# A change to a kernel

A Trainium2 kernel in Tile. Each change is traced through the code before it is run; then its result is given, and at the end why.

## The inputs

From the reference program:

~~~python
D_MODEL = 2048
BATCH = 1
SEQ = 256
DEPTH = 1
D_MIX = D_MODEL
DA_WIDTH = D_MIX // 2
DA_HEADS = 8
DA_HEAD_V = DA_WIDTH // DA_HEADS
DA_HEAD_QK = DA_HEAD_V // 2
GLA_WIDTH = D_MIX - DA_WIDTH
GLA_HEADS = 4
GLA_KEY_DIM = GLA_WIDTH // 2
GLA_HEAD_K = GLA_KEY_DIM // GLA_HEADS
GLA_HEAD_V = GLA_WIDTH // GLA_HEADS
GLA_GATE_RANK = 16
GLA_GATE_NORMALIZER = 16.0
GLA_CHUNK = 64
Q_BLOCK = 128
D_FF = ((8 * D_MODEL // 3 + 255) // 256) * 256
CONV_WIDTH = 3
NORM_EPS = 1e-6
N_MOD = 6
PROJ_SIZES = (DA_WIDTH, DA_WIDTH, DA_WIDTH,
              GLA_KEY_DIM, GLA_KEY_DIM, GLA_WIDTH,
              GLA_WIDTH, GLA_GATE_RANK)
N_PROJ = sum(PROJ_SIZES)
PROJ_SPLITS = tuple(int(s) for s in np.cumsum(PROJ_SIZES)[:-1])
kernel_name = "hybrid_diffattn_gla_convffn_adaln"
_drawn_inputs = setup_inputs
def setup_inputs(seed: int = 0) -> dict:
    key = jax.random.key(seed)
    ks = jax.random.split(key, 20)
    n = jax.random.normal
    f = jnp.float32
    return {
        "x": n(ks[0], (BATCH, SEQ, D_MODEL), f),
        "c": n(ks[1], (BATCH, D_MODEL), f),
        "w_ada": n(ks[2], (DEPTH, D_MODEL, N_MOD * D_MODEL), f) * D_MODEL ** -0.5,
        "b_ada": n(ks[3], (DEPTH, N_MOD * D_MODEL), f) * 0.02,
        "g_mix_norm": 1.0 + 0.02 * n(ks[4], (DEPTH, D_MODEL), f),
        "w_in": n(ks[5], (DEPTH, D_MODEL, N_PROJ), f) * D_MODEL ** -0.5,
        "diff_lambda": 0.1 * n(ks[6], (DEPTH, 4, DA_HEAD_QK), f),
        "g_diff_subln": 1.0 + 0.02 * n(ks[7], (DEPTH, DA_HEAD_V), f),
        "w_gk_up": n(ks[8], (DEPTH, GLA_GATE_RANK, GLA_KEY_DIM), f) * GLA_GATE_RANK ** -0.5,
        "b_gk": 0.02 * n(ks[9], (DEPTH, GLA_KEY_DIM), f),
        "g_gla_norm": 1.0 + 0.02 * n(ks[10], (DEPTH, GLA_HEAD_V), f),
        "w_o": n(ks[11], (DEPTH, D_MIX, D_MODEL), f) * D_MIX ** -0.5,
        "g_ffn_norm": 1.0 + 0.02 * n(ks[12], (DEPTH, D_MODEL), f),
        "w_up": n(ks[13], (DEPTH, D_MODEL, 2 * D_FF), f) * D_MODEL ** -0.5,
        "w_conv": n(ks[14], (DEPTH, CONV_WIDTH, D_FF), f) * CONV_WIDTH ** -0.5,
        "b_conv": 0.02 * n(ks[15], (DEPTH, D_FF), f),
        "w_down": n(ks[16], (DEPTH, D_FF, D_MODEL), f) * D_FF ** -0.5,
        "g_final": 1.0 + 0.02 * n(ks[17], (D_MODEL,), f),
    }
def setup_inputs(seed=0):
    import zlib
    import numpy as np
    out = dict(_drawn_inputs(seed))
    spreads = {}
    factors = {'g_mix_norm': 4.398,
     'g_diff_subln': 62.624,
     'b_gk': 23.42,
     'g_gla_norm': 31.189,
     'g_ffn_norm': 13.275,
     'b_conv': 21.309,
     'g_final': 23.784}
    for name, (base, spread) in spreads.items():
        noise = np.random.default_rng([zlib.crc32(name.encode()), seed]).standard_normal(out[name].shape)
        drawn = base * np.exp(spread * noise) if base else spread * noise
        out[name] = __import__('jax').numpy.asarray(drawn.astype(out[name].dtype))
    for name, factor in factors.items():
        out[name] = (out[name] * factor).astype(out[name].dtype)
    return out
~~~

## The kernel

This version passes the check below. Parts that the changes do not touch are left out, as marked.

~~~python
import math
from contextlib import ExitStack
import concourse.bass as bass
from concourse import mybir
from concourse._compat import with_exitstack
F32 = mybir.dt.float32
F32R = mybir.dt.float32r
BF16 = mybir.dt.bfloat16
U8 = mybir.dt.uint8
AF = mybir.ActivationFunctionType
ALU = mybir.AluOpType
AX = mybir.AxisListType
P = 128
T = 256
NTB = T // P
D = 2048
KT = D // P
KGROUPS = (2, 4, 4, 6)
DA_HEADS = 8
GLA_HEADS = 4
D_FF = 5632
NCH = D_FF // 512
FT = D_FF // P
EPS = 1e-6
DA_SCALE = 64 ** -0.5
GLA_SCALE = 128 ** -0.5
LAM_INIT = 0.8 - 0.6 * math.exp(-0.3 * 0)
NLEV = 7
R_K, R_LAST, R_LATER, R_WO, R_SP, R_UP = 1.2, 0.8, 0.5, 0.5, 1.0, 0.2
F_GLA, F_DA0, F_DA1 = 1.8, 1.5, 1.6
TAIL_O = 0
UGROUPS = (4, 4, 8)
NSP = 7
NK = 9
FIRST_PE = (1, 3, 15)
C_DQ, C_DK, C_DV, C_GQ, C_GK, C_GV, C_GG, C_LOW = 0, 1024, 2048, 3072, 3584, 4096, 5120, 6144
@with_exitstack
def tile_decoder_layer(
    ctx: ExitStack, tc, x, c, w_ada, b_ada, g_mix_norm, w_in, diff_lambda, g_diff_subln,
    w_gk_up, b_gk, g_gla_norm, w_o, g_ffn_norm, w_up, w_conv, b_conv, w_down, g_final, out,
):
    nc = tc.nc
    PSUM = bass.MemoryType.PSUM
    V, A, G, PE = nc.vector, nc.scalar, nc.gpsimd, nc.tensor
    const = ctx.enter_context(tc.tile_pool(name="const", bufs=1))
    xpool = ctx.enter_context(tc.tile_pool(name="xpool", bufs=1))
    accp = ctx.enter_context(tc.tile_pool(name="accp", bufs=2))
    stage = ctx.enter_context(tc.tile_pool(name="stage", bufs=1))
    ktp = ctx.enter_context(tc.tile_pool(name="ktp", bufs=8))
    RAW, WH, WL = 5, 3, 3
# ... lines 51 to 54 left out
    w_down_v = w_down[0].rearrange("(kt p) n -> p kt n", p=P)
    def kt_tile(name):
        return ktp.tile([P, 2, 2, T], F32R, tag="kt", name=name)
    bg, credit, rate = [], [0.0], [0.0]
    fg, fcredit, frate = [], [0.0], [0.0]
    def fstep():
        while fg:
            if next(fg[0], "end") != "end":
                return
            fg.pop(0)
    def fdrain():
        while fg:
            fstep()
    def step():
        while bg:
            if next(bg[0][1], "end") != "end":
                return
            bg.pop(0)
    def drain(name):
        while any(n == name for n, _ in bg):
            step()
    def load_unit(view, kt, c0):
        credit[0] += rate[0]
        while credit[0] >= 1.0:
            credit[0] -= 1.0
            step()
        fcredit[0] = fcredit[0] + frate[0] if fg else 0.0
        while fcredit[0] >= 1.0:
            fcredit[0] -= 1.0
            fstep()
        raw = stage.tile([P, 2, 512], F32, tag="raw", name="raw", bufs=RAW)
        nc.sync.dma_start(out=raw, in_=view[:, kt:kt + 2, c0:c0 + 512])
        h = stage.tile([P, 2, 512], F32R, tag="wh", name="wh", bufs=WH)
        l = stage.tile([P, 2, 512], F32R, tag="wl", name="wl", bufs=WL)
        A.activation(h, raw, AF.Copy)
        V.tensor_tensor(l, raw, h, op=ALU.subtract)
        return h, l
    def b_block(ps, view, c0, kts, xt, first, last, done=None, tail=0):
        units = kts[::2]
        groups = [[kt] for kt in units[:len(units) - tail]] + ([units[-tail:]] if tail else [])
        for gi, group in enumerate(groups):
            ws = [(kt, *load_unit(view, kt, c0)) for kt in group]
            seq = [(kt, h, l, j, m) for kt, h, l in ws for j in range(2) for m in range(4)]
            if len(group) > 1:
                seq.sort(key=lambda x: x[4] // 2)
            for kt, h, l, j, m in seq:
                k = kt + j
                ms = slice(m * P, (m + 1) * P)
                for i, (w, xx) in enumerate(((h, 0), (h, 1), (l, 0))):
                    PE.matmul(
                        ps[:, m * T:(m + 1) * T], w[:, j, ms], xt[k][:, xx, :],
                        start=(first and k == kts[0] and m % 2 == 0 and i == 0),
                        stop=(last and k == kts[-1] and m % 2 == 1 and i == 2),
                        skip_group_check=True,
                    )
                if done and k == kts[-1] and m % 2:
                    done(m - 1)
                    done(m)
    def a_block(ps, view, c0, kts, xt, first, last, tbs=(0, 1)):
        for kt in kts[::2]:
            h, l = load_unit(view, kt, c0)
            for j in range(2):
                k = kt + j
                for tb in tbs:
                    tsl = slice(tb * P, (tb + 1) * P)
                    for i, (w, xx) in enumerate(((h, 0), (l, 0), (h, 1))):
                        PE.matmul(
                            ps[:, tb * 512:(tb + 1) * 512], xt[k][:, xx, tsl], w[:, j, :],
                            start=(first and k == kts[0] and i == 0),
                            stop=(last and k == kts[-1] and i == 2),
                            skip_group_check=True,
                        )
    ident = const.tile([P, P], F32, name="ident")
    G.memset(ident, 0.0)
    G.affine_select(out=ident, in_=ident, compare_op=ALU.not_equal, fill=1.0, base=0,
                    pattern=[[-1, P]], channel_multiplier=1)
    ones = const.tile([P, P], F32, name="ones")
    V.memset(ones, 1.0)
    EPSN = {P: 0, T: 1, D: 2}
    epsn = const.tile([P, 3], F32, name="epsn")
    for n, i in EPSN.items():
        V.memset(epsn[:, i:i + 1], n * EPS)
    def exp_ln_tables():
        tc.keep_in_program_order(A.preload_act_table_set("natural_log_exp_and_others"))
    def rsqrt_m2(dst, src, n, t):
        A.activation(dst, src, AF.Ln, bias=epsn[:, EPSN[n]:EPSN[n] + 1])
        A.activation(dst, dst, AF.Exp, scale=-0.5)
        V.tensor_tensor(t, dst, dst, op=ALU.mult)
        V.scalar_tensor_tensor(t, src, n * EPS, t, op0=ALU.add, op1=ALU.mult)
        V.scalar_tensor_tensor(dst, t, -3.0, dst, op0=ALU.add, op1=ALU.mult)
    vecs = [c[0], g_mix_norm[0], g_ffn_norm[0]]
    cols = const.tile([P, 3 * KT], F32, name="cols")
    bcol = const.tile([P, 6 * KT], F32, name="bcol")
    nconv = const.tile([P, 4, FT], F32, name="nconv")
    xT = xpool.tile([P, KT, T], F32, name="xT")
    s2 = const.tile([P, KT], F32, name="s2")
    sh2 = const.tile([P, KT], F32, name="sh2")
    gt1 = const.tile([P, KT], F32, name="gt1")
    gt2 = const.tile([P, KT], F32, name="gt2")
    w_ada4 = w_ada_v.rearrange("p kt (s n) -> p kt s n", n=D)
    CK, GM, GF = 0, KT, 2 * KT
    def ada_gen(segs, width, c0, finish, psp, on_pe=()):
        n = width * len(segs)
        per = 1024 // n
        acc = accp.tile([P, n], F32, tag="acc", name="acc")
        ps, began = None, False
        n_end = sum(k in on_pe for k in (KT - 2, KT - 1)) // 2 * 2
        if on_pe:
            ps = psp().tile([P, 512], F32, tag="ms", name="ps_mod")
        def columns(src, col):
            for i in range(n // P):
                PE.matmul(ps[:, i:i + 1], src[:, i * P:(i + 1) * P], col, start=(not began and i == 0),
                          stop=False, skip_group_check=True)
        for kt in range(0, KT, per):
            raw = stage.tile([P, per, n], F32, tag="raw", name="raw_a", bufs=RAW)
# ... lines 170 to 185 left out
            if kt + per == KT - n_end or kt + per == KT and not n_end:
                if not on_pe:
                    ps = psp().tile([P, 512], F32, tag="ms", name="ps_mod")
# ... lines 189 to 192 left out
    def mod_cols(s_out, sh_out, seg, g_off, k0, n):
        def finish(ps):
            a, b = k0, k0 + n
            V.tensor_tensor(sh_out[:, a:b], ps[:, 0:n], bcol[:, seg * KT + a:seg * KT + b], op=ALU.add)
            V.tensor_tensor(s_out[:, a:b], ps[:, n:2 * n],
                            bcol[:, (seg + 1) * KT + a:(seg + 1) * KT + b], op=ALU.add)
            V.scalar_tensor_tensor(s_out[:, a:b], s_out[:, a:b], 1.0, cols[:, g_off + a:g_off + b],
                                   op0=ALU.add, op1=ALU.mult)
        return finish
    def gate_cols(dst, seg, hf):
        def finish(ps):
            V.tensor_tensor(dst[:, hf * 8:(hf + 1) * 8], ps[:, 0:8],
                            bcol[:, seg * KT + hf * 8:seg * KT + (hf + 1) * 8], op=ALU.add)
        return finish
    def norm_T(tmp, rst, s_col, sh_col, k0, name, gran):
        res = kt_tile(name)
        val = tmp.tile([P, 2, T], F32, tag="xv", name="xv", bufs=2)
        for j in range(0, 2, gran):
            js = slice(j, j + gran)
            V.tensor_tensor(val[:, js], xT[:, k0 + j:k0 + j + gran],
                            rst.unsqueeze(1).to_broadcast([P, gran, T]), op=ALU.mult)
            for i in range(j, j + gran):
                k = k0 + i
                A.activation(val[:, i], val[:, i], AF.Identity, scale=s_col[:, k:k + 1], bias=sh_col[:, k:k + 1])
            A.activation(res[:, 0, js], val[:, js], AF.Copy)
            V.tensor_tensor(res[:, 1, js], val[:, js], res[:, 0, js], op=ALU.subtract)
        return [res[:, :, i] for i in range(2)]
    p1 = ExitStack()
    c1 = p1.enter_context(tc.tile_pool(name="c1", bufs=1))
    prj = p1.enter_context(tc.tile_pool(name="prj", bufs=1))
    t1 = p1.enter_context(tc.tile_pool(name="t1", bufs=1))
    psm = p1.enter_context(tc.tile_pool(name="psm", bufs=2, space=PSUM))
    pss = p1.enter_context(tc.tile_pool(name="pss", bufs=4, space=PSUM))
    tc.keep_in_program_order(A.preload_act_table_set("silu_and_others"))
    colst = t1.tile([3 * KT, P], F32, tag="w4", name="colst", bufs=3)
    bst = t1.tile([6 * KT, P], F32, tag="w4", name="bst", bufs=3)
    for i, v in enumerate(vecs):
        (nc.sync, nc.scalar, nc.scalar)[i].dma_start(
            out=colst[i * KT:(i + 1) * KT], in_=v.rearrange("(r p) -> r p", p=P))
    nc.scalar.dma_start(out=bst, in_=b_ada[0].rearrange("(r p) -> r p", p=P))
    ps = pss.tile([P, 512], F32, tag="ms", name="ps_cols")
    PE.transpose(ps[:, 0:3 * KT], colst, ident[0:3 * KT, 0:3 * KT])
    V.tensor_copy(cols, ps[:, 0:3 * KT])
    A.activation(cols[:, CK:CK + KT], cols[:, CK:CK + KT], AF.Silu)
    exp_ln_tables()
    V.tensor_scalar(cols[:, GM:GM + 2 * KT], cols[:, GM:GM + 2 * KT], -0.5 * math.sqrt(D), None, op0=ALU.mult)
    ps = pss.tile([P, 512], F32, tag="ms", name="ps_bcol")
    PE.transpose(ps[:, 0:6 * KT], bst, ident[0:6 * KT, 0:6 * KT])
    A.activation(bcol, ps[:, 0:6 * KT], AF.Copy)
    xtok = [[ktp.tile([P, D // 2], F32, tag="kt", name=f"xtok{tb}{hf}") for hf in range(2)] for tb in range(NTB)]
    for tb in range(NTB):
        for hf in range(2):
            nc.scalar.dma_start(out=xtok[tb][hf], in_=x[0, tb * P:(tb + 1) * P, hf * 1024:(hf + 1) * 1024])
    s1 = c1.tile([P, KT], F32, name="s1")
    sh1 = c1.tile([P, KT], F32, name="sh1")
    causal = c1.tile([P, NTB, T], BF16, name="causal")
    wlowh = c1.tile([P, KT, 16], F32R, name="wlowh")
    wlowl = c1.tile([P, KT, 16], F32R, name="wlowl")
    gdiff = c1.tile([P, P], F32, name="gdiff")
    ggla = c1.tile([P, T], F32, name="ggla")
    lam2 = c1.tile([P, 2], F32, name="lam2")
    neglam = c1.tile([P, 1], F32, name="neglam")
    identh = c1.tile([P, DA_HEADS, P], BF16, name="identh")
    cmat = c1.tile([P, NLEV + 2, P], F32R, name="cmat")
    masks = c1.tile([P, NLEV, P], U8, name="masks")
    lowT = c1.tile([32, T], F32, name="lowT")
    def setup_consts():
        dlam = t1.tile([P, 6, 64], F32, tag="w4", name="dlam", bufs=3)
        dl2 = dlam[:, 4:6]
        wlow = t1.tile([P, KT, 16], F32, tag="w4", name="wlow", bufs=3)
        cz = t1.tile([P, NTB, T], F32, tag="w4", name="cz", bufs=3)
        nc.scalar.dma_start(out=wlow, in_=w_in_v[:, :, C_LOW:C_LOW + 16])
        nc.scalar.dma_start(out=gdiff, in_=g_diff_subln[0].partition_broadcast(P))
        nc.scalar.dma_start(out=ggla, in_=g_gla_norm[0].partition_broadcast(P))
        nc.scalar.dma_start(out=dlam[:, 0:4], in_=diff_lambda[0].partition_broadcast(P))
        A.activation(wlowh, wlow, AF.Copy)
        V.tensor_tensor(wlowl, wlow, wlowh, op=ALU.subtract)
        V.tensor_scalar(gdiff, gdiff, -0.5 * (1.0 - LAM_INIT) * math.sqrt(P), None, op0=ALU.mult)
        V.tensor_scalar(ggla, ggla, -0.5 * GLA_SCALE * math.sqrt(T), None, op0=ALU.mult)
        G.memset(lowT, 1.0)
        V.tensor_tensor(dl2, dlam[:, 0:4:2], dlam[:, 1:4:2], op=ALU.mult)
        V.tensor_reduce(lam2, dl2, axis=AX.X, op=ALU.add)
        A.activation(lam2, lam2, AF.Exp)
        V.tensor_tensor(neglam, lam2[:, 1:2], lam2[:, 0:1], op=ALU.subtract)
        V.tensor_scalar(neglam, neglam, -LAM_INIT, None, op0=ALU.add)
        for tb in range(NTB):
            G.iota(cz[:, tb], pattern=[[1, T]], base=-tb * P, channel_multiplier=-1,
                   allow_small_or_imprecise_dtypes=True)
            G.affine_select(out=cz[:, tb], in_=cz[:, tb], compare_op=ALU.is_ge, fill=-1e30,
                            base=tb * P, pattern=[[-1, T]], channel_multiplier=1)
        V.tensor_copy(causal, cz)
        for h in range(DA_HEADS):
            V.tensor_scalar(identh[:, h], ident, 2.0 ** -(h + 1) / DA_SCALE, None, op0=ALU.mult)
        for l in range(NLEV + 2):
            cf = t1.tile([P, P], F32, tag="w4", name="cf", bufs=3)
            G.memset(cf, 1.0)
            if l < NLEV:
                h = 1 << l
                nb = P // (2 * h)
                v = cf.rearrange("p (n two h) -> p n two h", two=2, h=h)
                f, s = v[:, :, 0, :], v[:, :, 1, :]
# ... lines 294 to 308 left out
        for l in range(NLEV):
            h = 1 << l
            nb = P // (2 * h)
            mf = t1.tile([P, P], F32, tag="w4", name="mf", bufs=3)
# ... lines 313 to 315 left out
            G.affine_select(out=s, in_=s, compare_op=ALU.is_ge, fill=0.0, base=0,
                            pattern=[[-2 * h, nb], [0, h]], channel_multiplier=1)
            G.affine_select(out=s, in_=s, compare_op=ALU.is_ge, fill=0.0, base=h - 1,
                            pattern=[[2 * h, nb], [0, h]], channel_multiplier=-1)
            V.tensor_copy(masks[:, l], mf)
    BLOCKS = [
        ("gk", C_GK, True), ("gq", C_GQ, True), ("gv0", C_GV, False), ("gv1", C_GV + 512, False),
        ("gg0", C_GG, False), ("gg1", C_GG + 512, False),
        ("dq0", C_DQ, True), ("dk0", C_DK, True), ("dv0", C_DV, False),
        ("dq1", C_DQ + 512, True), ("dk1", C_DK + 512, True), ("dv1", C_DV + 512, False),
    ]
    BLOCKS, LATER = BLOCKS[:NK], BLOCKS[NK:]
    pj = {n: prj.tile([P, 1024], F32, name=f"pj_{n}") for n, _, _ in BLOCKS}
    def silu_gates():
        for hp in range(2):
            A.activation(pj[f"gg{hp}"], pj[f"gg{hp}"], AF.Silu)
        exp_ln_tables()
        for hp in range(2):
            gv = pj[f"gg{hp}"].rearrange("p (a b) -> p a b", b=T)
            V.tensor_tensor(gv, gv, ggla.unsqueeze(1).to_broadcast([P, 4, T]), op=ALU.mult)
    lsh = c1.tile([P, NTB, 512], F32R, name="lsh")
    lsl = c1.tile([P, NTB, 512], F32R, name="lsl")
    def log_decay():
        wgk = t1.tile([32, 512], F32, tag="w4", name="wgk", bufs=3)
        G.memset(wgk, 0.0)
        nc.scalar.dma_start(out=wgk[0:16], in_=w_gk_up[0])
        nc.scalar.dma_start(out=wgk[16:17], in_=b_gk[0:1, :])
        for tb in range(NTB):
            ps = pss.tile([P, 512], F32, tag="ms", name="ps_z")
            PE.matmul(ps, lowT[:, tb * P:(tb + 1) * P], wgk, start=True, stop=True)
            e = t1.tile([P, 512], F32, tag="w4", name="lse", bufs=3)
            m = t1.tile([P, 512], F32, tag="w4", name="lsm", bufs=3)
            A.activation(e, ps, AF.Abs)
            V.tensor_scalar(m, ps, 0.0, None, op0=ALU.min)
            A.activation(e, e, AF.Exp, scale=-1.0)
            A.activation(e, e, AF.Ln, bias=1.0)
            V.tensor_tensor(m, m, e, op=ALU.subtract)
            A.activation(lsh[:, tb], m, AF.Copy)
            V.tensor_tensor(lsl[:, tb], m, lsh[:, tb], op=ALU.subtract)
    def finish_T(ps, dst, xi):
        n = ps.shape[1] // T
        pv = ps.rearrange("p (n t) -> p n t", t=T)
        A.activation(dst[:, 0, xi:xi + n], pv, AF.Copy)
        V.tensor_tensor(dst[:, 1, xi:xi + n], pv, dst[:, 0, xi:xi + n], op=ALU.subtract)
    Ws, gates_ready = {}, []
    def gla_a(hd):
        hp, hh = hd // 2, hd % 2
        if hd % 2 == 0:
            W = [t1.tile([P, 4, NTB, P], F32, tag=f"W{i}", name=f"W{i}") for i in range(2)]
        else:
            W = [prj.tile([P, 4, NTB, P], F32, tag=f"pj_{n}", name=f"W_{n}") for n in ("dk1", "dv1")]
        hsl = slice(hd * P, (hd + 1) * P)
        for tb in range(NTB):
            for half in range(2):
                ps = pss.tile([P, 512], F32, tag="ms", name="ps_e")
# ... lines 371 to 390 left out
        for tb, src in ((0, kv), (1, qv)):
# ... lines 392 to 394 left out
    def gla_b(hd):
        W = Ws[hd]
# ... lines 397 to 399 left out
        at = t1.tile([P, 3, P], F32, tag="at", name="at", bufs=2)
        a01 = at[:, 0:2]
        for e in range(0, NLEV + 1, 2):
            ps = pss.tile([P, 512], F32, tag="ms", name="ps_a")
# ... lines 404 to 417 left out
        pc = pss.tile([P, 512], F32, tag="ms", name="ps_c")
# ... lines 419 to 421 left out
        po = pss.tile([P, 512], F32, tag="ms", name="ps_o")
# ... lines 423 to 427 left out
        ss, rr, rt = (t1.tile([P, NTB], F32, tag=f"ogs{i}", name=f"ogs{i}", bufs=2) for i in range(3))
        sq = t1.tile([P, T], F32, tag="ogq", name="ogq", bufs=2)
        for tb in range(NTB):
# ... lines 431 to 436 left out
        for tb in range(NTB):
# ... lines 438 to 440 left out
    def gla_T(hd):
        hp, hh = hd // 2, hd % 2
        mixT[4 + hd] = kt_tile(f"mixT{4 + hd}")
        pt = pss.tile([P, 512], F32, tag="ms", name="ps_t")
        for i in range(2):
            for tb in range(NTB):
                c0 = tb * 512 + hh * T + i * P
                PE.transpose(pt[:, i * T + tb * P:i * T + (tb + 1) * P], pj[f"gg{hp}"][:, c0:c0 + P], ident)
        finish_T(pt, mixT[4 + hd], 0)
    da_st = {}
    def da_a(h):
        b, hb = h // 4, h % 4
        q, k = pj[f"dq{b}"], pj[f"dk{b}"]
        st = t1.tile([P, NTB, 8], F32, tag="st", name="st", bufs=3)
        pt = prj.tile([P, NTB, 2, T], F32, tag=("pj_gv0", "pj_gv1")[h % 2], name="pt")
        ps = [pss.tile([P, 512], F32, tag="ms", name=f"ps_s{m}") for m in range(2)]
# ... lines 457 to 475 left out
    def da_b(h):
# ... lines 477 to 479 left out
        pd_ps = pss.tile([P, 512], F32, tag="ms", name="ps_pd")
        V.reciprocal(st[:, :, 4:6], st[:, :, 2:4])
        V.scalar_tensor_tensor(st[:, :, 6:7], st[:, :, 5:6], neglam[:, 0:1], st[:, :, 2:3],
                               op0=ALU.mult, op1=ALU.mult)
        for tb in range(NTB):
            n = (tb + 1) * P
            V.scalar_tensor_tensor(ptile[:, tb, 0, 0:n], ptile[:, tb, 1, 0:n], st[:, tb, 6:7],
                                   ptile[:, tb, 0, 0:n], op0=ALU.mult, op1=ALU.add)
        for i, (tb, kb) in enumerate(((0, 0), (1, 0), (1, 1))):
            PE.transpose(pd_ps[:, i * P:(i + 1) * P], ptile[:, tb, 0, kb * P:(kb + 1) * P], ident)
        pdT = t1.tile([P, 3, P], F32, tag="at", name="pdT", bufs=2)
        A.activation(pdT, pd_ps[:, 0:384].rearrange("p (a b) -> p a b", b=P), AF.Copy)
        yield
        po = pss.tile([P, 512], F32, tag="ms", name="ps_od")
        v0, v1 = (v[:, tb * 512 + hb * P:tb * 512 + (hb + 1) * P] for tb in range(2))
        PE.matmul(po[:, 0:P], pdT[:, 0], v0, start=True, stop=True, skip_group_check=True)
        PE.matmul(po[:, P:2 * P], pdT[:, 1], v0, start=False, stop=False, skip_group_check=True)
        PE.matmul(po[:, P:2 * P], pdT[:, 2], v1, start=False, stop=True, skip_group_check=True)
        yield
        o = pj[f"dq{b}"][:, hb * T:(hb + 1) * T].rearrange("p (t n) -> p t n", t=NTB)
        sq = t1.tile([P, P], F32, tag="odq", name="odq", bufs=1)
        ss, rr, rt = (t1.tile([P, NTB], F32, tag=f"ods{i}", name=f"ods{i}", bufs=2) for i in range(3))
        for tb in range(NTB):
            A.activation(sq, po[:, tb * P:(tb + 1) * P], AF.Square, scale=st[:, tb, 4:5],
                         accum_out=ss[:, tb:tb + 1])
        rsqrt_m2(rr, ss, P, rt)
        V.tensor_tensor(rr, rr, st[:, :, 4], op=ALU.mult)
        for tb in range(NTB):
            V.scalar_tensor_tensor(o[:, tb], po[:, tb * P:(tb + 1) * P], rr[:, tb:tb + 1], gdiff,
                                   op0=ALU.mult, op1=ALU.mult)
        yield
    def da_T(hp):
        b, hb = hp // 2, hp % 2 * 2
        mixT[hp] = kt_tile(f"mixT{hp}")
        pt = pss.tile([P, 512], F32, tag="ms", name="ps_ot")
        for i in range(2):
            for tb in range(NTB):
                c0 = (hb + i) * T + tb * P
                PE.transpose(pt[:, i * T + tb * P:i * T + (tb + 1) * P], pj[f"dq{b}"][:, c0:c0 + P], ident)
        finish_T(pt, mixT[hp], 0)
    psp = [pss]
    def get_ps():
        return psp[0]
    KG = [list(range(sum(KGROUPS[:g]), sum(KGROUPS[:g + 1]))) for g in range(len(KGROUPS))]
    for k0 in range(0, KT, 2):
# ... lines 525 to 532 left out
    def steps(n):
        for _ in range(n):
            step()
    mixT = [None] * (KT // 2)
    def both(*gens):
        gens = list(gens)
        while gens:
            for g in list(gens):
                if next(g, "end") == "end":
                    gens.remove(g)
                else:
                    yield
    def gla():
        for hd in range(GLA_HEADS + 1):
            yield from both(*([gla_b(hd - 1)] if hd else []), *([gla_a(hd)] if hd < GLA_HEADS else []))
    def da(b):
        hs = list(range(4 * b, 4 * b + 4))
        for i in range(5):
            yield from both(*([da_b(hs[i - 1])] if i else []), *([da_a(hs[i])] if i < 4 else []))
            if b and i and i % 2 == 0:
                da_T(hs[i - 1] // 2)
                yield
    hT = []
    def need(kts):
        while len(hT) <= kts[-1]:
            k = len(hT)
            drain(f"ada1_{k}")
            hT.extend(norm_T(t1, rst1, s1, sh1, k, f"hT{k}", 1 if k == 0 else 2))
    def in_block(bi, ps, kts, first, last):
        n, c0, tr = BLOCKS[bi]
        need(kts)
        (b_block if tr else a_block)(ps, w_in_v, c0, kts, hT, first, last)
        if bi != 1:
            return
        if kts[0] == 0:
            setup_consts()
        pl = pss.tile([P, 512], F32, tag="ms", name="ps_low")
        for k in kts:
            for i, (w, xx) in enumerate(((wlowh, 0), (wlowh, 1), (wlowl, 0))):
                PE.matmul(pl[0:16, 0:T], w[:, k, :], hT[k][:, xx, :],
                          start=(k == kts[0] and i == 0), stop=(k == kts[-1] and i == 2))
        if kts[0] == 0:
            A.activation(lowT[0:16], pl[0:16, 0:T], AF.Copy)
        else:
            V.tensor_tensor(lowT[0:16], pl[0:16, 0:T], lowT[0:16], op=ALU.add)
    steps(5)
    rst1 = c1.tile([P, T], F32, name="rst1")
    rst2 = const.tile([P, T], F32, name="rst2")
    ps_r = pss.tile([P, 512], F32, tag="ms", name="ps_r")
    for tb in range(NTB):
        sq = t1.tile([P, D // 2], F32, tag="w4", name="sq", bufs=3)
        sqa = c1.tile([P, 4], F32, name="sqa", bufs=2)
        for hf in range(2):
            tc.keep_in_program_order(
                A.activation(sq, xtok[tb][hf], AF.Square, accum_out=sqa[:, hf:hf + 1]))
        V.tensor_tensor(sqa[:, 0:1], sqa[:, 0:1], sqa[:, 1:2], op=ALU.add)
        rsqrt_m2(sqa[:, 2:3], sqa[:, 0:1], D, sqa[:, 3:4])
        dg = t1.tile([P, P], F32, tag="w4", name="dg", bufs=3)
        V.tensor_scalar(dg, ident, sqa[:, 2:3], None, op0=ALU.mult)
        PE.matmul(ps_r[:, tb * P:(tb + 1) * P], ones, dg, start=True, stop=True)
    A.activation(rst1, ps_r[:, 0:T], AF.Copy)
    for k in range(0, KT, 2):
        ps = pss.tile([P, 512], F32, tag="ms", name="ps_xT")
        for j in range(2):
            for tb in range(NTB):
                PE.transpose(ps[:, j * T + tb * P:j * T + (tb + 1) * P],
                             xtok[tb][k // 8][:, (k % 8 + j) * P:(k % 8 + j + 1) * P], ident)
        A.activation(xT[:, k:k + 2], ps.rearrange("p (a b) -> p a b", b=T), AF.Copy)
    need([1])
    for g, kts in enumerate(KG):
        last = g == len(KG) - 1
        rate[0] = R_LAST if last else R_K
        def open_block(bi):
            ps = psm.tile([P, 1024], F32, tag="mm", name="ps_mm")
            if g:
                A.activation(ps, pj[BLOCKS[bi][0]], AF.Copy)
            return ps
# ... lines 610 to 633 left out
    fg.append(da(0))
    rate[0] = R_LATER
    for n, c0, tr in LATER:
        if n == "dk1":
            while len(fg) > 1:
                fstep()
            frate[0] = F_DA0
        pj[n] = prj.tile([P, 1024], F32, tag=f"pj_{n}", name=f"pj_{n}")
        ps = psm.tile([P, 1024], F32, tag="mm", name="ps_mm")
        (b_block if tr else a_block)(ps, w_in_v, c0, list(range(KT)), hT, True, True)
        A.activation(pj[n], ps, AF.Copy)
    fdrain()
    for hd in range(GLA_HEADS):
# ... lines 647 to 649 left out
    fg.append(da(1))
    frate[0] = F_DA1
    drain("gt1")
    KO = list(range(8, 16)) + list(range(0, 8))
    ps_q = pss.tile([P, 512], F32, tag="ms", name="ps_q")
    def wo_part(nb, ps, a, b):
        mix = [mixT[k // 2][:, :, k % 2] if mixT[k // 2] is not None else None for k in range(KT)]
        def done(m):
            k = nb * 4 + m
            V.scalar_tensor_tensor(xT[:, k], ps[:, m * T:(m + 1) * T], gt1[:, k:k + 1], xT[:, k],
                                   op0=ALU.mult, op1=ALU.add)
            sq = t1.tile([P, T], F32, tag="ogq", name="sq2", bufs=2)
            A.activation(sq, xT[:, k], AF.Square)
            PE.matmul(ps_q[:, 0:T], ones, sq, start=(k == 0), stop=(k == KT - 1))
        b_block(ps, w_o_v, nb * 512, KO[a:b], mix, a == 0, b == KT, done if b == KT else None,
                TAIL_O if nb == 3 else 0)
    rate[0] = R_WO
    po = [psm.tile([P, 1024], F32, tag="mm", name="ps_o") for _ in range(2)]
    for a, b in ((0, 8), (8, 12), (12, 16)):
        if b == KT:
            fdrain()
        for nb in range(2):
            wo_part(nb, po[nb], a, b)
    for j in range(4):
        cst = t1.tile([FT, P], F32, tag="w4", name="cst", bufs=3)
        src = w_conv[0, j] if j < 3 else b_conv[0]
        nc.scalar.dma_start(out=cst, in_=src.rearrange("(r p) -> r p", p=P))
        ps = pss.tile([P, 512], F32, tag="ms", name="ps_cv")
        PE.transpose(ps[:, 0:FT], cst, ident[0:FT, 0:FT])
        A.activation(nconv[:, j], ps[:, 0:FT], AF.Copy)
    for nb in range(2, 4):
        wo_part(nb, psm.tile([P, 1024], F32, tag="mm", name="ps_o"), 0, KT)
    rate[0] = 0.0
    drain("ada2_0")
    rt2 = t1.tile([P, T], F32, tag="ogq", name="rt2", bufs=2)
    rsqrt_m2(rst2, ps_q[:, 0:T], D, rt2)
    h2T = []
    def need2(tmp, kts):
        while len(h2T) <= kts[-1]:
            k = len(h2T)
            drain(f"ada2_{k // 4}")
            h2T.extend(norm_T(tmp, rst2, s2, sh2, k, f"h2T{k}", 1 if k == 0 else 2))
    UG = [list(range(sum(UGROUPS[:g]), sum(UGROUPS[:g + 1]))) for g in range(len(UGROUPS))]
    need2(t1, UG[0])
    p1.close()
    actp = ctx.enter_context(tc.tile_pool(name="actp", bufs=1))
    t2 = ctx.enter_context(tc.tile_pool(name="t2", bufs=1))
    psm = ctx.enter_context(tc.tile_pool(name="psm2", bufs=3, space=PSUM))
    pss = ctx.enter_context(tc.tile_pool(name="pss2", bufs=2, space=PSUM))
    psp[0] = pss
    spill = [actp.tile([P, 2, 1024], F32, tag=f"act{ch}", name=f"spill{ch}") for ch in range(NSP)]
    def up_block(ch, i, g, kts):
        ps = psm.tile([P, 1024], F32, tag="mm", name="ps_h")
        if g:
            A.activation(ps, spill[ch][:, i], AF.Copy)
        b_block(ps, w_up_v, (D_FF, 0)[i] + ch * 512, kts, h2T, g == 0, True)
        return ps
    for g, kts in enumerate(UG[:-1]):
        rate[0] = R_SP
        for ch in range(NSP):
            for i in range(2):
                if ch == NSP - 1 and i == 1:
                    rate[0] = 0.0
                    need2(t2, UG[g + 1])
                A.activation(spill[ch][:, i], up_block(ch, i, g, kts), AF.Copy)
    act = []
    rate[0] = R_UP
    for ch in range(NCH):
        first, kts = (len(UG) - 1, UG[-1]) if ch < NSP else (0, list(range(KT)))
        gv = up_block(ch, 0, first, kts).rearrange("p (m t) -> p m t", t=T)
        y = t2.tile([P, 4, T], F32, tag="w4", name="y", bufs=3)
        for m in range(4):
            f = ch * 4 + m
            A.activation(y[:, m], gv[:, m], AF.Identity, scale=nconv[:, 2, f:f + 1], bias=nconv[:, 3, f:f + 1])
            for s in (1, 2):
                V.scalar_tensor_tensor(y[:, m, s:T], gv[:, m, 0:T - s], nconv[:, 2 - s, f:f + 1], y[:, m, s:T],
                                       op0=ALU.mult, op1=ALU.add)
        A.activation(y, y, AF.Gelu)
        uv = up_block(ch, 1, first, kts).rearrange("p (m t) -> p m t", t=T)
        V.tensor_tensor(y, uv, y, op=ALU.mult)
        a = actp.tile([P, 2, 4, T], F32R, tag=f"act{ch}", name=f"act{ch}")
        A.activation(a[:, 0], y, AF.Copy)
        V.tensor_tensor(a[:, 1], y, a[:, 0], op=ALU.subtract)
        act += [a[:, :, m] for m in range(4)]
    gfin = [ktp.tile([P, D // 2], F32, tag="kt", name=f"gfin{hf}") for hf in range(2)]
    for hf in range(2):
        nc.scalar.dma_start(out=gfin[hf], in_=g_final[hf * 1024:(hf + 1) * 1024].partition_broadcast(P))
        A.activation(gfin[hf], gfin[hf], AF.Copy, scale=-0.5 * math.sqrt(D))
    z = [[ktp.tile([P, D // 2], F32, tag="kt", name=f"z{tb}{hf}") for hf in range(2)] for tb in range(NTB)]
    exp_ln_tables()
    ssq3 = const.tile([P, NTB, 4], F32, name="ssq3")
    ss3, rst3, rt3 = (const.tile([P, NTB], F32, name=n) for n in ("ss3", "rst3", "rt3"))
    KD = list(range(FT))
    for nb in range(4):
        ps = psm.tile([P, 1024], F32, tag="mm", name="ps_d")
        b_block(ps, w_down_v, nb * 512, KD, act, True, True)
        if nb == 0:
            rate[0] = 0.0
            drain("gt2")
        csl = slice(nb % 2 * 512, (nb % 2 + 1) * 512)
        for m in range(4):
            k = nb * 4 + m
            V.scalar_tensor_tensor(xT[:, k], ps[:, m * T:(m + 1) * T], gt2[:, k:k + 1], xT[:, k],
                                   op0=ALU.mult, op1=ALU.add)
        for tb in range(NTB):
            pt = pss.tile([P, 512], F32, tag="ms", name="ps_y")
            for m in range(4):
                PE.transpose(pt[:, m * P:(m + 1) * P], xT[:, nb * 4 + m, tb * P:(tb + 1) * P], ident)
            sq = t2.tile([P, 512], F32, tag="xv", name="sq3", bufs=2)
            A.activation(sq, pt, AF.Square, accum_out=ssq3[:, tb, nb:nb + 1])
            V.tensor_tensor(z[tb][nb // 2][:, csl], pt, gfin[nb // 2][:, csl], op=ALU.mult)
    for tb in range(NTB):
        V.tensor_reduce(ss3[:, tb:tb + 1], ssq3[:, tb], axis=AX.X, op=ALU.add)
        rsqrt_m2(rst3[:, tb:tb + 1], ss3[:, tb:tb + 1], D, rt3[:, tb:tb + 1])
        for hf in range(2):
            hs = slice(hf * 1024, (hf + 1) * 1024)
            zz = z[tb][hf]
            if hf == 0:
                V.tensor_scalar(zz, zz, rst3[:, tb:tb + 1], None, op0=ALU.mult)
            else:
                A.activation(zz, zz, AF.Copy, scale=rst3[:, tb:tb + 1])
            (nc.sync, nc.scalar)[hf].dma_start(out=out[0, tb * P:(tb + 1) * P, hs], in_=zz)
_INS = ['x', 'c', 'w_ada', 'b_ada', 'g_mix_norm', 'w_in', 'diff_lambda', 'g_diff_subln', 'w_gk_up', 'b_gk',
        'g_gla_norm', 'w_o', 'g_ffn_norm', 'w_up', 'w_conv', 'b_conv', 'w_down', 'g_final']
_OUTS = [((1, 256, 2048), 'float32')]
def kernel(**inputs):
# ... lines 776 to 779 left out
    from concourse.bass_utils import run_bass_kernel_spmd as _run
    nc = _bacc.Bacc("TRN2", target_bir_lowering=False, num_devices=1)
    arrays, args = {}, []
    for name in _INS:
        a = _np.ascontiguousarray(inputs[name])
        arrays[f"in_{name}_dram"] = a
        args.append(nc.dram_tensor(f"in_{name}_dram", a.shape, _mybir.dt.from_np(a.dtype), kind="ExternalInput").ap())
    for i, (shape, dtype) in enumerate(_OUTS):
        dt = _mybir.dt.from_np(_np.dtype(dtype))
        args.append(nc.dram_tensor(f"out_{i}_dram", shape, dt, kind="ExternalOutput").ap())
# ... lines 790 to 795 left out
~~~

## The check

Each version is built for the chip and then run in the instruction-level simulator with its race detector on. The run must end, and the outputs must be finite and agree with the reference within bounds. A version can fail by a data race, a semaphore race, a deadlock, NaN or inf, wrong values, a read of memory that it has not written, or a refusal by the build. The simulator fills memory that was never written with NaN and refuses most reads of bytes that still belong to an earlier tile. Tile gives a tile its slot at its first write; tiles of one tag take their slots in the order in which the code first writes them, while other ready work may be reordered; a deadlock over slots is found when the kernel is built.

## Change 1, to the kernel above

~~~diff
--- before.py
+++ after.py
@@ -26,9 +26,10 @@
 GLA_SCALE = 128 ** -0.5
 LAM_INIT = 0.8 - 0.6 * math.exp(-0.3 * 0)
 NLEV = 7
-R_K, R_LAST, R_LATER, R_WO, R_SP, R_UP = 1.2, 0.8, 0.5, 0.5, 1.0, 0.2
-F_GLA, F_DA0, F_DA1 = 1.8, 1.5, 1.6
-TAIL_O = 0
+R_K, R_LAST, R_LATER, R_WO, R_SP, R_UP = 1.2, 0.8, 0.5, 0.5, 1.05, 0.25
+F_GLA, F_DA0, F_DA1 = 2.0, 1.5, 1.6
+TAIL_O = 3
+TAIL_D = 2
 UGROUPS = (4, 4, 8)
 NSP = 7
 NK = 9
@@ -91,6 +92,7 @@
         return h, l
     def b_block(ps, view, c0, kts, xt, first, last, done=None, tail=0):
         units = kts[::2]
+        rest = None
         groups = [[kt] for kt in units[:len(units) - tail]] + ([units[-tail:]] if tail else [])
         for gi, group in enumerate(groups):
             ws = [(kt, *load_unit(view, kt, c0)) for kt in group]
@@ -107,9 +109,18 @@
                         stop=(last and k == kts[-1] and m % 2 == 1 and i == 2),
                         skip_group_check=True,
                     )
+                if rest:
+                    rest = (rest[0] - 1, rest[1])
+                    if rest[0] == 0:
+                        rest[1]()
+                        rest = None
                 if done and k == kts[-1] and m % 2:
                     done(m - 1)
-                    done(m)
+                    rest = (4, done(m))
+                    if not rest[1]:
+                        rest = None
+            if rest and group is groups[-1]:
+                rest[1]()
     def a_block(ps, view, c0, kts, xt, first, last, tbs=(0, 1)):
         for kt in kts[::2]:
             h, l = load_unit(view, kt, c0)
@@ -213,8 +224,12 @@
                             rst.unsqueeze(1).to_broadcast([P, gran, T]), op=ALU.mult)
             for i in range(j, j + gran):
                 k = k0 + i
+                if gran == 1:
+                    A.activation(res[:, 0, i], val[:, i], AF.Identity, scale=s_col[:, k:k + 1],
+                                 bias=sh_col[:, k:k + 1])
                 A.activation(val[:, i], val[:, i], AF.Identity, scale=s_col[:, k:k + 1], bias=sh_col[:, k:k + 1])
-            A.activation(res[:, 0, js], val[:, js], AF.Copy)
+            if gran > 1:
+                A.activation(res[:, 0, js], val[:, js], AF.Copy)
             V.tensor_tensor(res[:, 1, js], val[:, js], res[:, 0, js], op=ALU.subtract)
         return [res[:, :, i] for i in range(2)]
     p1 = ExitStack()
@@ -246,8 +261,7 @@
     s1 = c1.tile([P, KT], F32, name="s1")
     sh1 = c1.tile([P, KT], F32, name="sh1")
     causal = c1.tile([P, NTB, T], BF16, name="causal")
-    wlowh = c1.tile([P, KT, 16], F32R, name="wlowh")
-    wlowl = c1.tile([P, KT, 16], F32R, name="wlowl")
+    wlow2 = c1.tile([P, KT, 32], F32R, name="wlow2")
     gdiff = c1.tile([P, P], F32, name="gdiff")
     ggla = c1.tile([P, T], F32, name="ggla")
     lam2 = c1.tile([P, 2], F32, name="lam2")
@@ -255,7 +269,7 @@
     identh = c1.tile([P, DA_HEADS, P], BF16, name="identh")
     cmat = c1.tile([P, NLEV + 2, P], F32R, name="cmat")
     masks = c1.tile([P, NLEV, P], U8, name="masks")
-    lowT = c1.tile([32, T], F32, name="lowT")
+    lowT = c1.tile([64, T], F32, name="lowT")
     def setup_consts():
         dlam = t1.tile([P, 6, 64], F32, tag="w4", name="dlam", bufs=3)
         dl2 = dlam[:, 4:6]
@@ -265,8 +279,8 @@
         nc.scalar.dma_start(out=gdiff, in_=g_diff_subln[0].partition_broadcast(P))
         nc.scalar.dma_start(out=ggla, in_=g_gla_norm[0].partition_broadcast(P))
         nc.scalar.dma_start(out=dlam[:, 0:4], in_=diff_lambda[0].partition_broadcast(P))
-        A.activation(wlowh, wlow, AF.Copy)
-        V.tensor_tensor(wlowl, wlow, wlowh, op=ALU.subtract)
+        A.activation(wlow2[:, :, 0:16], wlow, AF.Copy)
+        V.tensor_tensor(wlow2[:, :, 16:32], wlow, wlow2[:, :, 0:16], op=ALU.subtract)
         V.tensor_scalar(gdiff, gdiff, -0.5 * (1.0 - LAM_INIT) * math.sqrt(P), None, op0=ALU.mult)
         V.tensor_scalar(ggla, ggla, -0.5 * GLA_SCALE * math.sqrt(T), None, op0=ALU.mult)
         G.memset(lowT, 1.0)
@@ -336,10 +350,11 @@
     lsh = c1.tile([P, NTB, 512], F32R, name="lsh")
     lsl = c1.tile([P, NTB, 512], F32R, name="lsl")
     def log_decay():
-        wgk = t1.tile([32, 512], F32, tag="w4", name="wgk", bufs=3)
+        wgk = t1.tile([64, 512], F32, tag="w4", name="wgk", bufs=3)
         G.memset(wgk, 0.0)
-        nc.scalar.dma_start(out=wgk[0:16], in_=w_gk_up[0])
-        nc.scalar.dma_start(out=wgk[16:17], in_=b_gk[0:1, :])
+        for i in range(2):
+            nc.scalar.dma_start(out=wgk[16 * i:16 * i + 16], in_=w_gk_up[0])
+        nc.scalar.dma_start(out=wgk[32:33], in_=b_gk[0:1, :])
         for tb in range(NTB):
             ps = pss.tile([P, 512], F32, tag="ms", name="ps_z")
             PE.matmul(ps, lowT[:, tb * P:(tb + 1) * P], wgk, start=True, stop=True)
@@ -497,7 +512,7 @@
         PE.matmul(po[:, P:2 * P], pdT[:, 2], v1, start=False, stop=True, skip_group_check=True)
         yield
         o = pj[f"dq{b}"][:, hb * T:(hb + 1) * T].rearrange("p (t n) -> p t n", t=NTB)
-        sq = t1.tile([P, P], F32, tag="odq", name="odq", bufs=1)
+        sq = t1.tile([P, P], F32, tag="odr", name="odq", bufs=1)
         ss, rr, rt = (t1.tile([P, NTB], F32, tag=f"ods{i}", name=f"ods{i}", bufs=2) for i in range(3))
         for tb in range(NTB):
             A.activation(sq, po[:, tb * P:(tb + 1) * P], AF.Square, scale=st[:, tb, 4:5],
@@ -568,13 +583,13 @@
             setup_consts()
         pl = pss.tile([P, 512], F32, tag="ms", name="ps_low")
         for k in kts:
-            for i, (w, xx) in enumerate(((wlowh, 0), (wlowh, 1), (wlowl, 0))):
-                PE.matmul(pl[0:16, 0:T], w[:, k, :], hT[k][:, xx, :],
-                          start=(k == kts[0] and i == 0), stop=(k == kts[-1] and i == 2))
+            for xx in range(2):
+                PE.matmul(pl[0:32, 0:T], wlow2[:, k, :], hT[k][:, xx, :],
+                          start=(k == kts[0] and xx == 0), stop=(k == kts[-1] and xx == 1))
         if kts[0] == 0:
-            A.activation(lowT[0:16], pl[0:16, 0:T], AF.Copy)
+            A.activation(lowT[0:32], pl[0:32, 0:T], AF.Copy)
         else:
-            V.tensor_tensor(lowT[0:16], pl[0:16, 0:T], lowT[0:16], op=ALU.add)
+            V.tensor_tensor(lowT[0:32], pl[0:32, 0:T], lowT[0:32], op=ALU.add)
     steps(5)
     rst1 = c1.tile([P, T], F32, name="rst1")
     rst2 = const.tile([P, T], F32, name="rst2")
@@ -651,6 +666,7 @@
     frate[0] = F_DA1
     drain("gt1")
     KO = list(range(8, 16)) + list(range(0, 8))
+    sqs = t1.tile([P, T], F32, tag="odq", name="sqs", bufs=1)
     ps_q = pss.tile([P, 512], F32, tag="ms", name="ps_q")
     def wo_part(nb, ps, a, b):
         mix = [mixT[k // 2][:, :, k % 2] if mixT[k // 2] is not None else None for k in range(KT)]
@@ -658,9 +674,17 @@
             k = nb * 4 + m
             V.scalar_tensor_tensor(xT[:, k], ps[:, m * T:(m + 1) * T], gt1[:, k:k + 1], xT[:, k],
                                    op0=ALU.mult, op1=ALU.add)
+            if k == 0:
+                A.activation(sqs, xT[:, k], AF.Square)
+                return
             sq = t1.tile([P, T], F32, tag="ogq", name="sq2", bufs=2)
             A.activation(sq, xT[:, k], AF.Square)
-            PE.matmul(ps_q[:, 0:T], ones, sq, start=(k == 0), stop=(k == KT - 1))
+            if k < KT - 2:
+                V.tensor_tensor(sqs, sq, sqs, op=ALU.add)
+            if k == KT - 3:
+                PE.matmul(ps_q[:, 0:T], ones, sqs, start=True, stop=False)
+            if k >= KT - 2:
+                PE.matmul(ps_q[:, 0:T], ones, sq, start=False, stop=(k == KT - 1))
         b_block(ps, w_o_v, nb * 512, KO[a:b], mix, a == 0, b == KT, done if b == KT else None,
                 TAIL_O if nb == 3 else 0)
     rate[0] = R_WO
@@ -731,36 +755,49 @@
         A.activation(a[:, 0], y, AF.Copy)
         V.tensor_tensor(a[:, 1], y, a[:, 0], op=ALU.subtract)
         act += [a[:, :, m] for m in range(4)]
+    exp_ln_tables()
     gfin = [ktp.tile([P, D // 2], F32, tag="kt", name=f"gfin{hf}") for hf in range(2)]
     for hf in range(2):
         nc.scalar.dma_start(out=gfin[hf], in_=g_final[hf * 1024:(hf + 1) * 1024].partition_broadcast(P))
         A.activation(gfin[hf], gfin[hf], AF.Copy, scale=-0.5 * math.sqrt(D))
     z = [[ktp.tile([P, D // 2], F32, tag="kt", name=f"z{tb}{hf}") for hf in range(2)] for tb in range(NTB)]
-    exp_ln_tables()
-    ssq3 = const.tile([P, NTB, 4], F32, name="ssq3")
+    ssq3 = const.tile([P, NTB, 8], F32, name="ssq3")
     ss3, rst3, rt3 = (const.tile([P, NTB], F32, name=n) for n in ("ss3", "rst3", "rt3"))
     KD = list(range(FT))
     for nb in range(4):
         ps = psm.tile([P, 1024], F32, tag="mm", name="ps_d")
-        b_block(ps, w_down_v, nb * 512, KD, act, True, True)
+        def done(m, nb=nb, ps=ps):
+            k = nb * 4 + m
+            V.scalar_tensor_tensor(xT[:, k], ps[:, m * T:(m + 1) * T], gt2[:, k:k + 1], xT[:, k],
+                                   op0=ALU.mult, op1=ALU.add)
+            if m % 2 == 0:
+                return
+            def back():
+                c0 = (k - 1) % 8 * P
+                for tb in range(NTB):
+                    pt = pss.tile([P, 512], F32, tag="ms", name="ps_y")
+                    for j in range(2):
+                        PE.transpose(pt[:, j * P:(j + 1) * P], xT[:, k - 1 + j, tb * P:(tb + 1) * P], ident)
+                    sq = t2.tile([P, T], F32, tag="xv", name="sq3", bufs=2)
+                    def square():
+                        A.activation(sq, pt[:, 0:T], AF.Square, accum_out=ssq3[:, tb, k // 2:k // 2 + 1])
+                    def scale():
+                        V.tensor_tensor(z[tb][nb // 2][:, c0:c0 + T], pt[:, 0:T],
+                                        gfin[nb // 2][:, c0:c0 + T], op=ALU.mult)
+                    for f in ((square, scale), (scale, square))[tb]:
+                        f()
+            return back
+        b_block(ps, w_down_v, nb * 512, KD, act, True, True, done if nb else None, TAIL_D if nb == 3 else 0)
         if nb == 0:
             rate[0] = 0.0
             drain("gt2")
-        csl = slice(nb % 2 * 512, (nb % 2 + 1) * 512)
-        for m in range(4):
-            k = nb * 4 + m
-            V.scalar_tensor_tensor(xT[:, k], ps[:, m * T:(m + 1) * T], gt2[:, k:k + 1], xT[:, k],
-                                   op0=ALU.mult, op1=ALU.add)
-        for tb in range(NTB):
-            pt = pss.tile([P, 512], F32, tag="ms", name="ps_y")
             for m in range(4):
-                PE.transpose(pt[:, m * P:(m + 1) * P], xT[:, nb * 4 + m, tb * P:(tb + 1) * P], ident)
-            sq = t2.tile([P, 512], F32, tag="xv", name="sq3", bufs=2)
-            A.activation(sq, pt, AF.Square, accum_out=ssq3[:, tb, nb:nb + 1])
-            V.tensor_tensor(z[tb][nb // 2][:, csl], pt, gfin[nb // 2][:, csl], op=ALU.mult)
+                back = done(m)
+                if m % 2:
+                    back()
+    V.tensor_reduce(ss3, ssq3, axis=AX.X, op=ALU.add)
+    rsqrt_m2(rst3, ss3, D, rt3)
     for tb in range(NTB):
-        V.tensor_reduce(ss3[:, tb:tb + 1], ssq3[:, tb], axis=AX.X, op=ALU.add)
-        rsqrt_m2(rst3[:, tb:tb + 1], ss3[:, tb:tb + 1], D, rt3[:, tb:tb + 1])
         for hf in range(2):
             hs = slice(hf * 1024, (hf + 1) * 1024)
             zz = z[tb][hf]
~~~

### Trace

1. Hunks in order.
   - Constants: `R_SP`, `R_UP` and `F_GLA` rise, `TAIL_O` goes from 0 to 3, and `TAIL_D = 2` is new.
   - `b_block`: gains `rest`, a deferred callback that counts down over `seq` items.
   - `norm_T`: at gran 1, `res[:, 0, i]` is written straight from `val` by Identity.
   - `wlowh`/`wlowl`: become `wlow2` [P, KT, 32]. `lowT` and `wgk` become 64 rows, and `pl` uses rows 0:32.
   - da_b: scratch takes tag `odr`. The new tile `sqs` [P, T] takes tag `odq`, bufs=1.
   - wo_part `done`: sums squares into `sqs`, then uses three matmuls into `ps_q`.
   - `exp_ln_tables()`: moves up. `ssq3` becomes [P, 2, 8].
   - Down projection: `done` returns `back`, which transposes, squares and scales. The final reduce covers both tb at once.

2. Tail groups against stage slots. With `TAIL_O = 3`, nb == 3 has 8 units, so there are five single groups and one group of three. `ws = [(kt, *load_unit(view, kt, c0)) for kt in group]` holds three `wh` and three `wl` tiles at once. Can the third get a slot? `RAW, WH, WL = 5, 3, 3`, and the tiles of the previous groups are released by matmuls already written. `TAIL_D = 2` needs two. The background steps called in between use tag `raw`, whose tiles inside `load_unit` are released by the activation and the subtraction. The ada_gen body is partly left out, but no printed line of it takes `wh` or `wl`. This closes on the count 3 ≤ 3.

3. `norm_T` at gran 1. Is `val` overwritten before `res` reads it? `A.activation(res[:, 0, i], val[:, i], AF.Identity, ...)` is written before the in-place `A.activation(val[:, i], val[:, i], ...)`, and Tile tracks the write after the read. Scale and bias are the same, so `res` hi is the rounded form of the same number, and the subtraction still gives the low part. For gran 2 the guarded Copy stays. Closed.

4. Low-rank gate. `wlow2[:, :, 0:16]` and `16:32` are both written in `setup_consts` before the matmuls of `bi == 1` with `kts[0] == 0`. The output `pl[0:32, 0:T]` holds hi weights times (h + l) in rows 0..15 and lo weights times (h + l) in rows 16..31. `lowT` is memset to 1.0 over 64 rows and rows 0:32 are then filled. In `wgk`, rows 0..15 and 16..31 are both `w_gk_up`, row 32 is the bias, and rows 33..63 are zero. Contraction over 64 gives hi + lo + bias, because `lowT` row 32 is 1.0. Every matmul, memset and copy operand here starts at partition 0. The values only gain the lo·lo term. Closed.

5. Space. `wlow2` is 16·32·4 = 2048 bytes per partition, equal to the two old tiles. `odr` plus the larger `odq` add 1024 bytes to `t1`. The total is not formed here, and the growth is small.

6. `ps_q` sum in wo_part. At k = 0, `sqs` gets its first write and `done` returns. For k = 1..13, `k < KT - 2` adds `sq`. At k = 13 the matmul with `start=True` reads `sqs` after the addition of 13. For k = 14 and 15, `sq` goes in with start=False, with stop at 15. Each k counts once. The Trainium skill's PSUM page says first_mm clears only the bits of its own bank, and the later two matmuls then accumulate on set bits. `done` returns None on every path, so `rest = (4, done(m))` is reset at once by `if not rest[1]`. With nb == 3 and tail 3, sorting by `x[4] // 2` puts done(0), done(1) before the m = 2, 3 work, and k order stays 12, 13, 14, 15. Closed.

7. Down projection, nb == 0. `done if nb else None` gives no callback. After `drain("gt2")` the explicit loop calls `back()` for m = 1 and m = 3. These are k = 1 and k = 3, which write `ssq3` columns 0 and 1 and z columns 0:256 and 256:512 of half 0. Inside `back`, `square` and `scale` run in the same trip that binds `pt`, `sq` and `tb`, so late binding does no harm. `ps_y` takes one of two `pss2` slots per trip and its readers follow. Closed.

8. Down projection, nb == 1. Does the countdown of 4 fit before the next `done`? Tail is 0, so the last group is one unit, kt = 42, with `seq` of 8 items: j = 0 m = 0..3, then j = 1 m = 0..3. `kts[-1]` is 43.
   - Items with j = 0: `rest` is None, k = 42, nothing.
   - k = 43, m = 0: m is even, nothing.
   - m = 1: done(0) runs, then `rest = (4, done(1))` holds the `back` for k = 5.
   - m = 2: `rest = (rest[0] - 1, rest[1])` gives 3.
   - m = 3: gives 2, which is not 0. Then `done and k == kts[-1] and m % 2` holds, done(2) runs, and `rest = (4, done(3))` overwrites the pair.

   The closure for k = 5 is dropped without a call. After the loop, `if rest and group is groups[-1]: rest[1]()` calls only the one for k = 7.

9. The same run for nb == 2 drops the closure for k = 9 and calls k = 11. For nb == 3, `TAIL_D = 2` makes the last group 16 items: 8 with m in (0, 1), then 8 with m in (2, 3). The `back` of m = 1 is set at the eighth item, counts down over the next four and runs at the twelfth. The `back` of m = 3 runs after the loop. So nb == 3 is complete, and the loss is confined to k = 5 and k = 9.

10. What the lost calls leave. `ssq3[:, tb, k // 2:k // 2 + 1]` is never written at column 2 (k = 5) or column 4 (k = 9), for both tb. `ssq3` is a fresh const tile with no memset anywhere. z for k = 5 misses c0 = 4·128 = 512, so 512:768 of `z[tb][0]`; for k = 9 it misses 0:256 of `z[tb][1]`. No other printed line writes them before they are read.

11. First reader. `V.tensor_reduce(ss3, ssq3, axis=AX.X, op=ALU.add)` reads all 8 columns, including the two never written. Later `V.tensor_scalar(zz, zz, ...)` and the Copy with scale read whole z tiles, whose missing columns sit in `ktp` slots of tag `kt` that served earlier tiles (xtok, hT, mixT, h2T). Either read touches bytes that no instruction wrote under that name. The order is fixed by Python at build time, so no schedule avoids it.

12. Remaining places. The moved `exp_ln_tables()` still follows the last Gelu, and Copy, Square, Ln and Exp come after it. `rsqrt_m2(rst3, ss3, D, rt3)` on [P, 2] matches its shapes. The changed rates `R_SP` and `R_UP` are backed by `drain` calls before the columns' uses, and `F_GLA` by the `fstep` loop and `fdrain()`.

13. Weighing. One fault is found, certain on every schedule: `rest` is overwritten in an untailed last group, so two column pairs of `ssq3` and z are never produced. What is met first is a read of unwritten memory, at the reduce or at the z scaling. NaN from the never-written `ssq3` columns is the neighbouring way the same fault could show. The forecast is a failure by reading memory that was never written or still holds an earlier tile's data.

Verdict before the run: it reads memory that it has not written, or goes out of bounds (chance of passing: 3 in 100).

### Result

The version read memory that it had not written, or went out of bounds.

~~~text
RuntimeError: Attempt to read data for sbuf tensor ssq3_11339 (id: 1381) accessed memory that's partially uninitialized
~~~

## Trying a fix

Step 8 found this fault and step 10 its trace in `ssq3`, the tensor named in the message (`ssq3_11339`): columns 2 and 4 lack a writer. A repair must call the pending `rest[1]` before `rest = (4, done(m))` replaces it, whatever the group length.

~~~diff
--- before.py
+++ after.py
@@ -116,4 +116,6 @@
                         rest = None
                 if done and k == kts[-1] and m % 2:
+                    if rest:
+                        rest[1]()
                     done(m - 1)
                     rest = (4, done(m))
~~~

For nb == 1 and 2 the closures of k = 5 and k = 9 now run at m = 3, and those of k = 7 and k = 11 after the loop, so all eight `ssq3` columns and every z column get a writer. For nb == 3 nothing changes, since the count is spent by the twelfth item. Each `back` still uses the two `ms` slots in order and keeps none. The remaining risk is a value error that the stopped run hid. Chance of passing: 93 in 100.

The patched version passed the check.

The run confirms that all of `ssq3` is now written before it is read; the patched version was not run on a chip. The patch cures the fault. It gives up part of the deferral for nb 1 and 2: the first `back` runs after two items instead of four. Using `TAIL_D` for those nb too would, by step 9's count, also leave room for four. No hunk was tested alone.

## Why change 1 failed

The rule comes from the code: `rest` holds one callback, so a new store must not come before the held one has run, and an untailed last group leaves fewer items between two stores than the countdown needs. The check's refusal of unwritten memory made the loss visible.

Before the change nothing was deferred: after each `b_block`, plain loops transposed, squared and scaled all four m, so every column had its writer. A chip would be harmed too: by the code, the sums of squares would include whatever bytes lay there, and output columns would come from unwritten z (not run).

The trace in hindsight. Step 8 decided it, by counting two items between two `done` pairs against a countdown of 4; steps 9 and 10 carried it to the columns. Those three steps hold. The result settles step 13's either-or: the read of `ssq3` is reported, not the z read, and not the neighbouring NaN.

Step 2 rested partly on left-out lines, the `ada_gen` body, and step 5 did not form the space total. The patched version leaves those places alone and passed, so the simulator and the build raise no objection there.

To carry over. When a change defers work in a single pending variable with a countdown, count the items between two successive stores for every loop shape, here untailed and tailed groups, and check that no store replaces a callback not yet run.
